# A change to a kernel

A Trainium2 kernel in raw Bass. Each change is traced through the code before it is run; then its result is given, and at the end why.

## The inputs

From the reference program:

~~~python
D_MODEL = 1024
BATCH = 1
SEQ = 512
DEPTH = 1
N_ATTN_HEADS = 8
HEAD_DIM = 64
ATTN_WIDTH = N_ATTN_HEADS * HEAD_DIM
N_CONV_GROUPS = 8
CONV_GROUP_DIM = 64
CONV_WIDTH = N_CONV_GROUPS * CONV_GROUP_DIM
CONV_KSIZE = 3
D_FF = 2816
Q_BLOCK = 128
N_SUBLAYERS = 3
N_MOD = 3
EPS = 1e-6
FFN_RES_WEIGHT = 0.5
MIX_IN_WIDTH = 3 * CONV_WIDTH + 3 * ATTN_WIDTH + 2 * D_MODEL
CHUNK = 64
PLE_DIM = 256
GMLP_GROUPS = 8
GMLP_GROUP_DIM = 128
GMLP_WIDTH = GMLP_GROUPS * GMLP_GROUP_DIM
GMLP_BLOCK = 128
FOX_HEADS = 16
FOX_HEAD_DIM = 64
FOX_WIDTH = FOX_HEADS * FOX_HEAD_DIM
CONV_WIDTH_2 = 3
N_BRANCH = 2
IN_COLS = 2 * GMLP_WIDTH + 3 * FOX_WIDTH + FOX_HEADS + N_BRANCH * D_MODEL
_drawn_inputs = setup_inputs
def setup_inputs(seed=0):
    out = dict(first_inputs(seed))
    for name, value in second_inputs(seed + 1).items():
        if name != "x":
            out[name + "_2"] = value
    return out
def setup_inputs(seed=0):
    import zlib
    import numpy as np
    out = dict(_drawn_inputs(seed))
    spreads = {}
    factors = {'norm1_g': 8.0,
     'norm2_g': 6.278,
     'b_merge': 8.0,
     'norm3_g': 45.82,
     'norm_mix_g_2': 4.313,
     'gmlp_ln_g_2': 8.0,
     'gmlp_ln_b_2': 8.0,
     'norm_ffn_g_2': 12.215,
     'conv_b_2': 12.459,
     'norm_ple_g_2': 200.0,
     'norm_final_g_2': 22.534,
     'gmlp_b_s_2': 3.014,
     'p_2': 8.0,
     'w_ple_2': 8.0,
     'w_ple_gate_2': 8.0}
    for name, (base, spread) in spreads.items():
        noise = np.random.default_rng([zlib.crc32(name.encode()), seed]).standard_normal(out[name].shape)
        drawn = base * np.exp(spread * noise) if base else spread * noise
        out[name] = __import__('jax').numpy.asarray(drawn.astype(out[name].dtype))
    for name, factor in factors.items():
        out[name] = (out[name] * factor).astype(out[name].dtype)
    return out
~~~

## The kernel

This version passes the check below. Parts that the changes do not touch are left out, as marked.

~~~python
import numpy as np
import concourse.bass as bass
import concourse.mybir as mybir
F32 = mybir.dt.float32
F32R = mybir.dt.float32r
BF16 = mybir.dt.bfloat16
OP = mybir.AluOpType
FN = mybir.ActivationFunctionType
D = 1024
S = 512
FF = 2816
KD = D // 128
NF = FF // 128
# ... lines 14 to 16 left out
PART_OF = [p for p, (_, n) in enumerate(PARTS) for _ in range(n)]
COLS = {}
NCOLS = 0
for _name, _n in [("c", 8), ("b_ada", 72), ("norm1_g", 8), ("norm2_g", 8), ("norm3_g", 8),
# ... lines 21 to 24 left out
    NCOLS += _n
SHIFT1, SCALE1, GATE1, SHIFT2, SCALE2, GATE2, SHIFT3, SCALE3, GATE3 = range(9)
MOD_ORDER = [SCALE1, SHIFT1, GATE1, SCALE2, SHIFT2, GATE2, SCALE3, SHIFT3, GATE3]
# ... lines 28 to 38 stand in the diff
def fox_fills():
    counts = []
    for p in range(1, 8):
# ... lines 42 to 45 left out
def ada_scaled(v):
    return v % 3 == 1 or v in (GATE1, GATE3)
# ... lines 48 to 51 left out
    def add(tag, ap, width=1024):
# ... lines 53 to 141 left out
    def inc(self, *event):
        self.raised += self.by
        assert self.value[event] == self.raised, (self.sem.name, event)
        return self.sem, self.by
class Signals:
    def __init__(self, nc):
        def new(name, events, by=1):
            return Signal(nc, name, list(events), by)
        tiles = range(KD)
# ... lines 151 to 157 left out
        self.ada_in = [new(f"ada_in{j}", [(i,) for i in range(j, len(PIECES), NADA)], 16)
                       for j in range(NADA)]
# ... lines 160 to 172 left out
        for n, item in enumerate(raw_fillers()):
            io[2 + n % 2].append(("raw out", *item))
        self.tmp_io = [new(f"tmp_io{j}", events, 16) for j, events in enumerate(io)]
# ... lines 176 to 181 left out
        self.zu_in = [new(f"zu_in{m}", [()], 16) for m in tiles]
        self.gate_in = [new(f"gate_in{j}", [("gb", m) for m in range(j, KD, 2)] +
                            [("ga", m) for m in range(j, KD, 2)], 16) for j in range(2)]
# ... lines 185 to 190 stand in the diff
                               ("ffn3",), ("end", 0), ("end", 1)])
        self.ple_mm = new("ple_mm", [(n,) for n in range(KD)])
# ... lines 193 to 200 left out
        self.gate_mm = new("gate_mm", [(half, m) for half in range(2) for m in tiles])
        self.c_silu = new("c_silu", [()])
# ... lines 203 to 209 stand in the diff
        self.a_hi = new("a_hi", [("ffn1", f) for f in range(NF)] + [("ep", 0, 0), ("ep", 0, 1)] +
                        [("ep", 1, 0), ("ep", 1, 1)] + [("ffn2", f) for f in range(NF)] +
# ... lines 212 to 238 left out
        self.sig = new("sig", [(half, m) for half in range(2) for m in tiles])
        self.const_v = new("const_v", [("idb",), ("mask1",), ("mask2",), ("ntri",), ("none",)])
# ... lines 241 to 255 stand in the diff
        self.resid = new("resid", [("ffn1", p, m) for p in range(3) for m in tiles] +
                         [("mix", m) for m in tiles] +
# ... lines 258 to 288 left out
        self.g_raw = new("g_raw", [(g, x) for g in tiles for x in ("bias", "gate")])
        self.g_lo = new("g_lo", [(g,) for g in tiles])
        self.ma = new("ma", [(m, x) for m in tiles for x in ("gate", "sum")])
        self.zp = new("zp", [("pad",)] + [(e, f) for f in range(NF) for e in ("gate", "up")])
        self.conv = new("conv", [(e, f, j) for f in range(NF) for e in ("gate", "up")
                                 for j in (1, 0)])
        self.e_raw = new("e_raw", [(half, m) for half in range(2) for m in tiles])
# ... lines 296 to 305 stand in the diff
        self.prob = new("prob", [(h, i) for h in range(16) for i in (3, 2, 1, 0)])
        self.zrstd = new("zrstd", [()])
# ... lines 308 to 311 left out
        self.engine = engine
        self.seen = {}
    def wait_ge(self, sem, value):
        if self.seen.get(sem.name, 0) < value:
            self.engine.wait_ge(sem, value)
            self.seen[sem.name] = value
# ... lines 318 to 321 left out
        self.at = 16512
        put = self.put
        self.UH, self.UL = put("UH", [128, KD, S], F32R), put("UL", [128, KD, S], F32R)
# ... lines 325 to 329 left out
        self.CA = put("CA", [128, KD], F32)
        self.ONE = put("ONE", [128, 8], F32)
        self.NEGHALF = put("NEGHALF", [128, 4], F32)
        self.VAR = put("VAR", [128, 16], F32)
        self.R = put("R", [128, 16], F32)
# ... lines 335 to 338 left out
        self.NTRIR = put("NTRIR", [128, 128], F32R)
        self.NONER = put("NONER", [128, 128], F32R)
# ... lines 341 to 346 left out
        at = self.at
# ... lines 348 to 350 left out
        self.TMP = put("TMP", [128, 4, S], F32)
# ... lines 352 to 354 left out
        self.H = put("H", [128, KD, S], F32)
# ... lines 356 to 365 left out
        at = self.at
# ... lines 367 to 372 left out
        put, self.at = self.put, self.arena
        self.AH1, self.AL1 = put("AH1", [128, 8, S], F32R), put("AL1", [128, 8, S], F32R)
        self.SIL1 = put("SIL1", [128, 2, S], F32)
        self.ADA = put("ADA", [128, NADA, D], F32)
# ... lines 377 to 380 left out
        put, self.at = self.put, self.h_at
# ... lines 382 to 401 left out
        put, self.at = self.put, self.arena
# ... lines 403 to 406 left out
        put, self.at = self.put, self.h_at
# ... lines 408 to 416 left out
        put, self.at = self.put, self.g_at
# ... lines 418 to 426 left out
        put, self.at = self.put, self.h_at
# ... lines 428 to 434 left out
class Weights:
# ... lines 436 to 440 left out
        self.at = {tag: c for c, (tag, _, _) in enumerate(self.order)}
# ... lines 442 to 467 left out
        mem, w = self.s.mem, self.order[c][2]
# ... lines 469 to 475 left out
    def load(self, last):
        s, on = self.s, self.s.on_sync
        while self.next_in <= min(last, self.n - 1):
            c = self.next_in
            self.next_in += 1
            _, ap, w = self.order[c]
# ... lines 482 to 484 left out
    def round(self, last):
        s, on = self.s, self.s.on_act
        while self.next_hi <= min(last, self.n - 1):
            c = self.next_hi
            self.next_hi += 1
            hi, _ = self.parts(c)
# ... lines 491 to 496 left out
        s, on = self.s, self.s.on_dve
# ... lines 498 to 509 left out
        s, on = self.s, self.s.on_pool
# ... lines 511 to 523 left out
    at = 0
# ... lines 525 to 534 left out
    tiles = range(KD)
# ... lines 536 to 539 left out
    at = 1
# ... lines 541 to 546 left out
    at = 0
# ... lines 548 to 552 left out
    at = 0
    take([0, 1], *[("fox " + kind, m) for kind, m in fox_fillers()])
    at = 2
# ... lines 556 to 564 left out
class Program(Signals):
    def __init__(self, nc, a, out):
# ... lines 567 to 570 left out
        self.on_pe, self.on_act, self.on_dve = Waiting(self.pe), Waiting(self.act), Waiting(self.dve)
        self.on_pool, self.on_sync = Waiting(self.pool), Waiting(self.sync)
        self.mem = Memory(nc)
        self.P = nc.alloc_psum_tensor("P", [128, 8, 512], F32)
        self.Z = self.P[:, 2:5, :].rearrange("p b c -> p (b c)")[:, 0:1280]
        self.W = Weights(self, a)
        self.bank = bank_plan()
        self.drained = {b: [] for b in range(8)}
# ... lines 579 to 581 left out
    def col(self, name, i=0):
        c = COLS[name][0] + i
        return self.mem.COLS[:, c:c + 1]
    def mod(self, v, m):
        return self.mem.MOD[:, v * KD + m:v * KD + m + 1]
    def mod_ready(self, v, m):
        return self.ada(PIECES.index((v, m)), "made" if ada_scaled(v) else "sum")
# ... lines 589 to 606 left out
def pe_bank(s, b):
    for e in s.drained[b]:
        s.on_pe.wait_ge(*e)
def pe_chunk(s, tag, hi, lo, n, ready, *drained):
    c, b, on = s.W.at[tag], s.bank[tag], s.on_pe
# ... lines 612 to 617 left out
        last = mm3(s.pe, s.P[:, b, :], (wh[:, cut], wl[:, cut]), (hi[:, i, :], lo[:, i, :]),
                   i == 0, i == n - 1)
    last.then_inc(*s.W.done.inc(c))
    s.drained[b] = list(drained)
def pe_group(s, tags, hi, lo, n, ready, drained, order=None):
    cs, on = [s.W.at[tag] for tag in tags], s.on_pe
    for a, i in order or [(a, i) for i in range(n) for a in range(len(tags))]:
# ... lines 625 to 631 left out
        last = mm3(s.pe, s.P[:, b, :], (wh[:, cut], wl[:, cut]), (hi[:, i, :], lo[:, i, :]),
                   i == 0, i == n - 1)
        if i == n - 1:
            last.then_inc(*s.W.done.inc(c))
            s.drained[b] = [drained(a)]
def pe_narrow(s, tag, m0, hi, lo, ready, which, drained):
    c, on = s.W.at[tag], s.on_pe
# ... lines 639 to 651 left out
    for m, b in enumerate(banks):
        s.drained[b] = [drained(m0 + m)]
def pe_tokens(s, kind, q, ready, drained):
    c, on, mem = s.W.at[(*kind, q)], s.on_pe, s.mem
    wh, wl = s.W.parts(c)
    on.wait_ge(*s.W.ready(c))
    for e in range(2):
        i = 2 * q + e
        on.wait_ge(*ready(i))
        for tb in range(4):
# ... lines 662 to 670 left out
            if i == KD - 1:
                s.drained[b] = [drained(tb)]
    last.then_inc(*s.W.done.inc(c))
def pe_sums(s, name, var, *accs):
    b = 5 if name == "start" else 7
    if s.small:
        s.on_pe.wait_ge(*s.small)
    for acc in accs:
        s.on_pe.wait_ge(*s.total(name, acc, KD - 1))
# ... lines 680 to 686 left out
def pe_row(s, r, name, drained, b=6):
    pe_bank(s, b)
    for tb in range(4):
        last = s.pe.matmul(s.P[:, b, tb * 128:(tb + 1) * 128],
                           r[:, tb:tb + 1].to_broadcast([128, 128]), s.mem.IDF[:, :],
                           start=tb == 0, stop=tb == 3, skip_group_check=True)
    last.then_inc(*s.row.inc(*name))
    s.drained[b] = [drained]
def pe_embedding(s, t, hi, lo):
# ... lines 696 to 698 left out
    s.on_pe.wait_ge(*s.W.ready(s.W.at["ple", q]))
    s.on_pe.wait_ge(*s.ep_lo(q, 1))
    pe_bank(s, b)
    for i in range(2):
        cut = slice((m * 2 + i) * 128, (m * 2 + i + 1) * 128)
        last = mm3(s.pe, s.P[:, b, :], (wh[:, cut], wl[:, cut]), (hi[:, 6 + i, :], lo[:, 6 + i, :]),
                   i == 0, i == 1)
    last.then_inc(*s.ple_mm.inc(t))
    s.drained[b] = [s.ple_raw(t)]
def pe_norm(s, name, q, hi, lo):
    mem = s.mem
    pe_embedding(s, 4 * q, hi, lo)
    pe_embedding(s, 4 * q + 1, hi, lo)
    pe_sums(s, name, s.var(name), 0)
    pe_embedding(s, 4 * q + 2, hi, lo)
# ... lines 714 to 719 stand in the diff
    on.wait_ge(*s.c_silu())
    on.wait_ge(*s.const_p("idf"))
    for m in range(KD):
        last = pe.matmul(s.P[:, 6 + m // 4, (m % 4) * 128:(m % 4 + 1) * 128],
                         mem.CA[:, m:m + 1].to_broadcast([128, 128]), mem.IDF[:, :],
# ... lines 725 to 733 stand in the diff
        todo = [(name, e, f) for f in range(f0, f0 + nf) for e in ("gate", "up")]
        if p == 0 and group:
            pe_group(s, todo[:group], mem.UH, mem.UL, KD, ready,
                     lambda a: done(*todo[a][1:]), order)
            todo = todo[group:]
        for n, tag in enumerate(todo):
            pe_chunk(s, tag, mem.UH, mem.UL, KD, ready, done(*tag[1:]))
            if name == "ffn3" and p == 0 and n == 0:
                pe_sums(s, "fox", s.var("fox"), 0)
            if name == "ffn3" and p == 0 and n == 1:
                s.on_pe.wait_ge(*s.rstd("fox"))
                pe_row(s, mem.R, ("fox",), s.rr("ffn3"))
        if back:
            pe_group(s, [(name, "down", p, m) for m in range(back)], hi, lo, nf,
                     lambda i: a_ready(f0 + i), lambda a: s.resid(name, p, a))
        for m in range(back, KD):
            pe_chunk(s, (name, "down", p, m), hi, lo, nf, lambda i: a_ready(f0 + i),
                     s.resid(name, p, m))
def first_order():
    at = {item: i for i, item in enumerate(ARRIVALS)}
# ... lines 754 to 760 stand in the diff
def pe_products(s, out, Q, K, KL, h, a, b, keys_first, start=True):
    p, e = (h // 2) % 2, h % 2
    for i, k in enumerate((K[e], KL[e])):
# ... lines 764 to 766 left out
        s.pe.matmul(out, x, y, start=start and i == 0, stop=False, skip_group_check=True)
def pe_values(s, V, name, h, hi, lo, free):
    pe, ob = s.pe, s.P[:, 7, :]
    for e in free:
        s.on_pe.wait_ge(*e)
    for j in range(4):
# ... lines 773 to 775 left out
        last = pe.matmul(ob[:, 128 * j:S], v, lo[:, of], start=False, stop=j == 3,
                         skip_group_check=True)
    last.then_inc(*s.value.inc(name, h))
def pe_mixer(s):
    pe, on, mem, Z = s.pe, s.on_pe, s.mem, s.Z
# ... lines 781 to 789 left out
    after = {"gb": lambda m: s.gb(m), "cx": lambda m: s.cx(m), "cc": lambda m: s.cv(m),
             "cb": lambda m: s.cb(m), "q": lambda m: s.qk_lo("a", 0, m),
             "k": lambda m: s.qk_lo("a", 1, m)}
    fillers = mixer_fillers()
    def fill(n=1):
        for _ in range(n):
# ... lines 796 to 801 left out
    for h in range(8):
# ... lines 803 to 812 left out
        on.wait_ge(*s.const_v("none"))
# ... lines 814 to 820 left out
        for j in range(4):
            of = slice(OFF[j], OFF[j] + WID[j])
            for part in (mem.SH, mem.SL):
                pe.matmul(Z[:, of], mem.NTRIR[:, :], part[:, of], start=False, stop=j == 3,
                          skip_group_check=True)
# ... lines 826 to 828 left out
        on.wait_ge(*s.soft_v(h, "sum lo"))
        for j in range(2):
            to = Z[:, OFF[j] + 128:OFF[j] + WID[j]]
            of = slice(OFF[j + 1] - 640, OFF[j + 1] - 640 + WID[j + 1])
            pe.matmul(to, mem.NONER[:, :], mem.RH[:, of], start=False, stop=False,
                      skip_group_check=True)
            last = pe.matmul(to, mem.NONER[:, :], mem.RL[:, of], start=False, stop=True,
                             skip_group_check=True)
# ... lines 837 to 843 left out
    for b in (2, 3, 4):
        s.drained[b] = [s.soft_a(7, "p")]
# ... lines 846 to 858 left out
def pe_fox(s):
    pe, on, mem, Z = s.pe, s.on_pe, s.mem, s.Z
    def ready(i):
        return s.u_lo("ffn2", i)
    def chunk(tag, *drained):
        pe_chunk(s, tag, mem.UH, mem.UL, KD, ready, *drained)
# ... lines 865 to 880 left out
        for _ in range(min(n, len(fillers))):
# ... lines 882 to 935 left out
        s.drained[b] = [s.zmax(15, 0), s.pt_lo(15, 2)]
    s.drained[5] = s.drained[6] = [s.pt_lo(15, 0)]
# ... lines 938 to 953 left out
        s.drained[b] = [s.g_raw(g, "bias")]
# ... lines 955 to 970 left out
def pe_last(s):
    pe, on, mem = s.pe, s.on_pe, s.mem
# ... lines 973 to 984 left out
        s.drained[b] = [s.e_raw(half, m)]
    def sums(half):
        j = end_slot(half, KD - 1)
        on.wait_ge(*s.small)
        for n, (src, e) in enumerate([(mem.SQ[:, half, :], s.total("end", half, KD - 2)),
                                      (mem.TMP[:, j, :], s.square("end", half, KD - 1))]):
            on.wait_ge(*e)
            for tb in range(2):
                last = pe.matmul(s.P[:, 7, tb:tb + 1], src[:, tb * 128:(tb + 1) * 128],
                                 mem.ONE[:, 0:1], start=n == 0 and tb == 0, stop=True,
                                 skip_group_check=True)
        last.then_inc(*s.sums.inc("end", half))
        s.small = s.var("end", half)
    def row(half):
# ... lines 999 to 1005 left out
        s.drained[6] = [s.o_row(half, KD - 1)]
# ... lines 1007 to 1057 left out
def act_square(s, name, m, src, free, acc=0, scale=1.0):
# ... lines 1059 to 1066 left out
    s.act.activation(dst, src, FN.Square, scale=scale).then_inc(*s.square.inc(name, acc, m))
def act_ple(s, t, free):
    s.on_act.wait_ge(*s.ple_mm(t))
    s.on_act.wait_ge(*free)
    s.act.activation(s.mem.TMP[:, t % 4, :], s.psum("ple", t), FN.Copy).then_inc(
        *s.ple_raw.inc(t))
def act_embedding(s, q, hi, PT, free):
    for i in range(2):
# ... lines 1075 to 1077 left out
        s.act.activation(hi[:, 6 + i, :], PT[:, i, :], FN.Copy).then_inc(*s.a_hi.inc("ep", q, i))
def act_norm(s, name, q, shift):
# ... lines 1080 to 1083 left out
    for i in range(KD):
        s.on_act.wait_ge(*s.scaled(name, i))
        s.on_act.wait_ge(*s.mod_ready(shift, i))
        s.on_act.wait_ge(*s.W.done(s.W.at[("ffn1", "up", NF - 1) if q == 0 else
                                          ("mix out", KD - 1)]))
        s.act.activation(s.mem.UH[:, i, :], s.mem.TMP[:, (i + 3) % 4, :], FN.Identity,
                         bias=s.mod(shift, i)).then_inc(*s.u_hi.inc(name, i))
def act_start(s):
    act, on, mem = s.act, s.on_act, s.mem
    c0 = COLS["c"][0]
    on.wait_ge(*s.cols_in())
    act.activation(mem.CA[:, :], mem.COLS[:, c0:c0 + KD], FN.Silu).then_inc(*s.c_silu.inc())
    for m in range(KD):
        on.wait_ge(*s.x_in[m // 2]())
        act_square(s, "start", m, mem.H[:, m, :], None)
    s.W.round(1)
    for m in range(KD):
        x = mem.TMP[:, m % 4, :]
# ... lines 1102 to 1111 stand in the diff
                   FN.Copy).then_inc(*s.c_all.inc())
    s.W.round(5)
def act_glu(s, name, e, f, hi, SIL, free):
    act, on = s.act, s.on_act
# ... lines 1116 to 1129 left out
    act.activation(hi[:, f - PARTS[p][0], :], SIL[:, f % 2, :], FN.Copy).then_inc(
        *s.a_hi.inc(name, f))
def act_first(s):
    mem, W = s.mem, s.W
# ... lines 1134 to 1158 left out
    act, on = s.act, s.on_act
# ... lines 1160 to 1164 left out
        last = act.activation(X[rows, p % 2, :], src[rows, :], FN.Copy, scale=scale)
# ... lines 1166 to 1168 left out
def act_head_out(s, e, h, hi, VT, free):
    act, on = s.act, s.on_act
# ... lines 1171 to 1173 left out
    act.activation(VT[rows, :], s.P[other, 7, :], FN.Copy).then_inc(*s.o_x.inc(e, h))
    on.wait_ge(*s.o_sum(e, h))
    act.activation(hi[rows, h // 2, :], VT[rows, :], FN.Copy).then_inc(*s.o_hi.inc(e, h))
def act_mixer(s):
    act, on, mem, W, Z = s.act, s.on_act, s.mem, s.W, s.Z
    act_norm(s, "ffn1", 0, SHIFT2)
    def v_evac(tb):
        src = s.psum("mix v", tb)
        hi, _ = value_parts(mem.V1, tb, 0)
# ... lines 1183 to 1185 left out
        act.activation(hi, by_head(src), FN.Copy).then_inc(*s.v_hi.inc("mix v", tb))
    def ga_evac(m):
# ... lines 1188 to 1190 left out
        act.activation(mem.GA[:, m, :], s.psum("mix ga", m), FN.Sigmoid,
                       bias=s.col("b_merge", m)).then_inc(*s.ga.inc(m))
# ... lines 1193 to 1196 left out
    def evac(kind, m):
        if kind in ("q", "k"):
            qk_evac(int(kind == "k"), m)
        elif kind == "gb":
# ... lines 1201 to 1207 left out
            act.activation(mem.TMP[:, 2 + m % 2, :], s.psum("mix gb", m), FN.Copy).then_inc(
                *s.gb.inc(m))
        elif kind == "cx":
# ... lines 1211 to 1213 left out
            act.activation(mem.CX[:, :], s.psum("mix cx", m), FN.Copy).then_inc(*s.cx.inc(m))
# ... lines 1215 to 1246 left out
        for _ in range(k):
# ... lines 1248 to 1251 left out
    for h in range(8):
        T = mem.T1
# ... lines 1254 to 1277 left out
        act.activation(x, x, FN.Sigmoid, bias=s.col("b_merge", 8 + m)).then_inc(*s.gbs.inc(m))
# ... lines 1279 to 1308 left out
    mem, W, on = s.mem, s.W, s.on_act
# ... lines 1310 to 1332 left out
    on, h = s.on_act, s.mem.H[:, m, :]
# ... lines 1334 to 1340 left out
def act_fox(s):
    act, on, mem, W = s.act, s.on_act, s.mem, s.W
    def v_evac(half, tb):
        src, r = s.psum("fox v", half, tb), mem.R[:, 4 + tb:5 + tb]
        hi, _ = value_parts(mem.V2, tb, half * 512)
# ... lines 1346 to 1349 left out
        act.activation(hi, by_head(src), FN.Copy, scale=r).then_inc(
            *s.v_hi.inc("fox v", half, tb))
# ... lines 1352 to 1383 left out
        for _ in range(min(k, len(fillers) - n)):
# ... lines 1385 to 1399 left out
        for j, bank, at, n in TURNED:
# ... lines 1401 to 1481 left out
def act_third(s):
    act, on, mem, W = s.act, s.on_act, s.mem, s.W
    def tap(e, f):
# ... lines 1485 to 1489 left out
        act.activation(mem.Y[:, n % 8, :], mem.ZP[:, n % 3, 2:S + 2], FN.Identity,
                       scale=s.col("conv_w_2", 4 * NF + i),
                       bias=s.col("conv_b_2", i)).then_inc(*s.tap.inc(e, f))
# ... lines 1493 to 1496 left out
    def upper(f):
# ... lines 1498 to 1501 left out
        act.activation(mem.AH3[:, f - PARTS[p][0], :], mem.Y[:, (2 * f + 1) % 8, :],
                       FN.Copy).then_inc(*s.a_hi.inc("ffn3", f))
    def out(m):
# ... lines 1505 to 1507 left out
        act.activation(mem.UH[:, m, :], x, FN.Copy, scale=s.col("norm_ple_g", m)).then_inc(
            *s.u_hi.inc("ffn3", m))
        act_square(s, "ffn3", m, x, s.sums("fox", 0))
    for p, (f0, nf) in enumerate(PARTS):
        for f in range(f0, f0 + nf + 1):
# ... lines 1513 to 1519 left out
            if f < f0 + nf:
                W.round(W.at["ffn3", "up", f] + 3)
                if f == 0:
                    on.wait_ge(*s.row("fox"))
                    on.wait_ge(*s.raw("zu", KD - 1))
                    act.activation(mem.RR[:, :], s.P[:, 6, :], FN.Copy).then_inc(
# ... lines 1526 to 1534 left out
def act_last(s):
    act, on, mem, W = s.act, s.on_act, s.mem, s.W
# ... lines 1537 to 1551 left out
    for n in range(18):
# ... lines 1553 to 1555 left out
        if n == 1:
            on.wait_ge(*s.row("ffn3"))
            on.wait_ge(*s.zp("up", NF - 1))
            act.activation(mem.RR[:, :], s.P[:, 6, :], FN.Copy).then_inc(*s.rr.inc("end"))
# ... lines 1560 to 1571 left out
def dve_total(s, name, m, acc=0):
    mem, on = s.mem, s.on_dve
    if m == 0:
        return
    slot, _ = square_slot(s, name, acc, m)
    on.wait_ge(*s.square(name, acc, m))
    if m > 1:
        on.wait_ge(*s.total(name, acc, m - 1))
    s.dve.tensor_tensor(mem.SQ[:, acc, :], mem.SQ[:, acc, :], mem.TMP[:, slot, :],
# ... lines 1581 to 1590 stand in the diff
            c = s.P[:, 6:8, :].rearrange("p a b -> p (a b)")
        else:
            on.wait_ge(*s.c_all())
            c = mem.CB[:, :]
        dve.tensor_tensor_reduce(piece, piece, c, 1.0, s.col("b_ada", v * KD + m), OP.mult,
                                 OP.add, mod).then_inc(*s.ada.inc(i, "sum"))
        if not ada_scaled(v):
            continue
        on.wait_ge(*s.ada(i, "sum"))
        if v % 3 == 1:
            g = s.col(("norm1_g", "norm2_g", "norm3_g")[v // 3], m)
            dve.tensor_scalar(mod, mod, 1.0, g, OP.add, OP.mult).then_inc(*s.ada.inc(i, "made"))
        else:
            dve.tensor_scalar(mod, mod, 0.5, None, OP.mult).then_inc(*s.ada.inc(i, "made"))
# ... lines 1605 to 1611 left out
def dve_start(s):
    dve, on, mem = s.dve, s.on_dve, s.mem
    s.next_ada = 0
    on.wait_ge(*s.const_p("idf"))
    dve.tensor_copy(mem.IDB[:, :], mem.IDF[:, :]).then_inc(*s.const_v.inc("idb"))
    on.wait_ge(*s.const_p("m1"))
    dve.tensor_copy(mem.MASK1[:, :], mem.TMP[:, 0, 0:128]).then_inc(*s.const_v.inc("mask1"))
    on.wait_ge(*s.const_p("m2"))
    dve.tensor_copy(mem.MASK2[:, :], mem.TMP[:, 2, 0:128]).then_inc(*s.const_v.inc("mask2"))
    dve.tensor_copy(mem.NTRIR[:, :], mem.NTRI).then_inc(*s.const_v.inc("ntri"))
    dve.tensor_copy(mem.NONER[:, :], mem.NONE).then_inc(*s.const_v.inc("none"))
    for m in range(1, KD):
# ... lines 1624 to 1644 stand in the diff
                      OP.mult).then_inc(*s.fgm.inc())
def dve_glu(s, name, e, f, hi, lo, SIL):
    dve, on = s.dve, s.on_dve
# ... lines 1648 to 1655 left out
    dve.tensor_tensor(lo[:, j, :], x, hi[:, j, :].bitcast(F32), OP.subtract).then_inc(
        *s.a_lo.inc(name, f))
def dve_down(s, name, p, m, gate, before):
# ... lines 1659 to 1661 left out
    s.on_dve.wait_ge(*s.mod_ready(gate, m))
# ... lines 1663 to 1665 left out
    mem, W = s.mem, s.W
# ... lines 1667 to 1694 left out
def dve_norm(s, name, q, scale, shift, before):
    dve, on, mem = s.dve, s.on_dve, s.mem
    dve_var(s, name, before)
    s.W.low(s.W.at["ple", q] + 3)
    def product(i):
# ... lines 1700 to 1704 left out
        else:
            on.wait_ge(*s.total(name, 0, 4))
        on.wait_ge(*(s.resid("ffn1", 2, i) if q == 0 else s.resid("mix", i)))
        on.wait_ge(*s.mod_ready(scale, i))
        dve.scalar_tensor_tensor(mem.TMP[:, (i + 3) % 4, :], mem.H[:, i, :], s.mod(scale, i),
                                 s.P[:, 6, :], OP.mult, OP.mult).then_inc(*s.scaled.inc(name, i))
    def lower(i):
        on.wait_ge(*s.scaled(name, i))
        on.wait_ge(*s.u_hi(name, i))
        on.wait_ge(*s.mod_ready(shift, i))
        dve.scalar_tensor_tensor(mem.UL[:, i, :], mem.TMP[:, (i + 3) % 4, :], s.mod(shift, i),
                                 mem.UH[:, i, :].bitcast(F32), OP.add, OP.subtract).then_inc(
# ... lines 1717 to 1735 left out
def dve_head_out(s, e, h, hi, lo, VT):
    dve, on = s.dve, s.on_dve
    rows, _ = head_rows(h)
    on.wait_ge(*s.o_x(e, h))
    dve.tensor_tensor(VT[rows, :], VT[rows, :], s.P[rows, 7, :], OP.add).then_inc(
# ... lines 1741 to 1743 left out
    dve.tensor_tensor(lo[rows, h // 2, :], VT[rows, :], hi[rows, h // 2, :].bitcast(F32),
                      OP.subtract).then_inc(*s.o_lo.inc(e, h))
def dve_mixer(s):
    dve, on, mem, W, Z = s.dve, s.on_dve, s.mem, s.W, s.Z
# ... lines 1748 to 1805 left out
        for _ in range(k):
# ... lines 1807 to 1810 left out
    for h in range(8):
        T = mem.T1
# ... lines 1813 to 1872 left out
    mem, W, on, dve = s.mem, s.W, s.on_dve, s.dve
# ... lines 1874 to 1904 left out
def dve_fox(s):
    dve, on, mem, W, Z = s.dve, s.on_dve, s.mem, s.W, s.Z
    V, R = mem.VAR, mem.R
# ... lines 1908 to 2005 left out
        for _ in range(min(k, len(fillers) - n)):
# ... lines 2007 to 2029 left out
        for j, bank, at, w in TURNED:
# ... lines 2031 to 2062 left out
    def normalise(tb):
        if tb == 0:
            on.wait_ge(*s.bn(1, 3))
            for i in range(4):
                last = dve.bn_aggr(MV[:, i, 0:2], ST[:, i, :])
            last.then_inc(*s.bn.inc("aggr"))
            on.wait_ge(*s.bn("aggr"))
            dve.tensor_scalar(MV[:, :, 2:3], MV[:, :, 1:2], EPS, None, OP.add).then_inc(
                *s.bn.inc("eps"))
        z = mem.ZV[:, tb, :]
        on.wait_ge(*s.zrstd())
        on.wait_ge(*s.lg_in())
        dve.scalar_tensor_tensor(z, z, MV[:, tb, 0:1], mem.LG, OP.subtract, OP.mult).then_inc(
            *s.zv_n.inc(tb, 0))
        on.wait_ge(*s.zv_n(tb, 0))
        on.wait_ge(*s.lb_in())
        dve.scalar_tensor_tensor(z, z, MV[:, tb, 3:4], mem.LB, OP.mult, OP.add).then_inc(
            *s.zv_n.inc(tb, 1))
# ... lines 2081 to 2087 left out
    def mixed(g):
        y = mem.TMP[:, g % 4, :]
        bias = mem.BS[:, g, :].unsqueeze(1).to_broadcast([128, 4, 128])
# ... lines 2091 to 2128 left out
        dve.tensor_tensor(x, x, mem.MB[:, m, :], OP.add).then_inc(*s.ma.inc(m, "sum"))
# ... lines 2130 to 2150 left out
    mem, on = s.mem, s.on_dve
# ... lines 2152 to 2157 left out
def dve_third(s):
    dve, on, mem, W = s.dve, s.on_dve, s.mem, s.W
    on.wait_ge(*W.done(W.at["fox out", KD - 1]))
    for i in range(3):
        last = dve.memset(mem.ZP[:, i, 0:2], 0.0)
# ... lines 2163 to 2183 left out
    def down(p, m):
# ... lines 2185 to 2187 left out
        if p == 0:
            on.wait_ge(*s.u_hi("fox", m))
# ... lines 2190 to 2212 left out
def dve_last(s):
    dve, on, mem, W = s.dve, s.on_dve, s.mem, s.W
    def total(half, m):
        if m in (0, KD - 1):
            return
        on.wait_ge(*s.square("end", half, m))
        if m > 1:
            on.wait_ge(*s.total("end", half, m - 1))
        dve.tensor_tensor(mem.SQ[:, half, 0:256], mem.SQ[:, half, 0:256],
                          mem.TMP[:, end_slot(half, m), 0:256], OP.add).then_inc(
                              *s.total.inc("end", half, m))
    def add(half, m):
# ... lines 2225 to 2230 left out
        on.wait_ge(*s.u_hi("ffn3", m))
# ... lines 2232 to 2244 left out
    def last(half, m0):
        hs = slice(256 * half, 256 * half + 256)
        for m in (m0, m0 + 1):
            on.wait_ge(*s.row("end", half))
            on.wait_ge(*s.x_end(half, m))
            dve.scalar_tensor_tensor(mem.Y[:, m, hs], mem.X[:, m, hs], s.col("norm_final_g", m),
                                     s.P[:, 6, 0:256], OP.mult, OP.mult).then_inc(
# ... lines 2252 to 2278 left out
def pool_power(s, out, in_, *name):
    s.pool.tensor_tensor(out, in_, s.mem.NEGHALF[:, 0:out.shape[1]], OP.pow).then_inc(
        *s.rstd.inc(*name))
def pool_start(s):
    pool, on, mem = s.pool, s.on_pool, s.mem
    for x, v in ((mem.ONE[:, :], 1.0), (mem.NEGHALF[:, :], -0.5), (mem.NONE, -1.0),
                 (mem.IDF[:, :], 1.0), (mem.TMP[:, 1, 0:128], 0.0)):
        pool.memset(x, v)
    pool.memset(mem.VAR[:, :], 1.0).then_inc(*s.const_p.inc("ones"))
    on.wait_ge(*s.const_p("ones"))
    for name, out, in_, op, fill, cols, cm in (
            ("idf", mem.IDF[:, :], mem.IDF[:, :], OP.is_equal, 0.0, 1, -1),
            ("ntri", mem.NTRI, mem.NONE, OP.is_ge, 0.0, -1, 1),
            ("m1", mem.TMP[:, 0, 0:128], mem.TMP[:, 1, 0:128], OP.is_gt, FAR, 1, -1),
            ("m2", mem.TMP[:, 2, 0:128], mem.TMP[:, 1, 0:128], OP.is_ge, FAR, -1, 1)):
# ... lines 2294 to 2307 stand in the diff
    for i in range(2):
        s.on_pool.wait_ge(*s.a_hi("ep", q, i))
        s.pool.tensor_tensor(lo[:, 6 + i, :], PT[:, i, :], hi[:, 6 + i, :].bitcast(F32),
                             OP.subtract).then_inc(*s.ep_lo.inc(q, i))
def pool_norm(s, name, before):
    s.on_pool.wait_ge(*s.var(name))
    s.on_pool.wait_ge(*s.row(before))
    pool_power(s, s.mem.R[:, 0:4], s.mem.VAR[:, 0:4], name)
# ... lines 2316 to 2319 left out
    pool, on, mem, W = s.pool, s.on_pool, s.mem, s.W
# ... lines 2321 to 2333 left out
def pool_fox(s):
    pool, on, mem, W = s.pool, s.on_pool, s.mem, s.W
# ... lines 2336 to 2357 left out
    pool.tensor_tensor(mem.MV[:, :, 3:4], mem.MV[:, :, 2:3], mem.NEGHALF[:, :].unsqueeze(2),
                       OP.pow).then_inc(*s.zrstd.inc())
    pool_norm(s, "fox", "ffn2")
def pool_third(s):
    pool, on, mem, W = s.pool, s.on_pool, s.mem, s.W
# ... lines 2363 to 2367 left out
    def lower(f):
# ... lines 2369 to 2371 left out
        pool.tensor_tensor(mem.AL3[:, j, :], mem.Y[:, (2 * f + 1) % 8, :],
                           mem.AH3[:, j, :].bitcast(F32), OP.subtract).then_inc(*s.a_lo_p.inc(f))
# ... lines 2374 to 2394 left out
def sync_modulation(s, last):
    while s.ada_at <= min(last, len(PIECES) - 1):
# ... lines 2397 to 2399 left out
        if i >= NADA:
            s.on_sync.wait_ge(*s.ada(i - NADA, "sum"))
        s.sync.dma_start(s.mem.ADA[:, i % NADA, :], s.a["w_ada"][v * KD + m]).then_inc(
# ... lines 2403 to 2407 left out
def sync_first(s):
    sync, on, mem, W = s.sync, s.on_sync, s.mem, s.W
    s.ada_at = 0
    sync.dma_start(mem.COLS[:, :], s.a["cols"]).then_inc(*s.cols_in.inc())
    for q in range(4):
        sync.dma_start(mem.H[:, 2 * q:2 * q + 2, :], s.a["x"][:, 2 * q:2 * q + 2, :]).then_inc(
# ... lines 2414 to 2450 left out
    sync, on, mem, W = s.sync, s.on_sync, s.mem, s.W
# ... lines 2452 to 2494 left out
def sync_fox(s):
    sync, on, mem, W = s.sync, s.on_sync, s.mem, s.W
# ... lines 2497 to 2522 left out
        for _ in range(min(k, len(fillers) - n)):
# ... lines 2524 to 2544 left out
    for m in range(KD):
        if m in (2, 4, 6):
            W.load(W.at["gmlp v", 0, m // 2] + 7)
        on.wait_ge(*s.tmp_io[2 + raws.index(("zu", m)) % 2]("raw out", "zu", m))
# ... lines 2549 to 2579 left out
def sync_last(s):
    sync, on, mem, W = s.sync, s.on_sync, s.mem, s.W
    W.load(W.n - 1)
    def fetch(n):
# ... lines 2584 to 2587 left out
        else:
            on.wait_ge(*W.done(W.at["fox out", KD - 1]))
            on.wait_ge(*s.ma(KD - 1, "sum"))
# ... lines 2591 to 2619 left out
def layout(v):
# ... lines 2621 to 2625 left out
    def packed_narrow(w, per):
        k, n = w.shape
        t = w.reshape(k // 128, 128, n // 128 // per, per, 128).transpose(2, 1, 3, 0, 4)
        return np.ascontiguousarray(t).reshape(n // 128 // per, 128, per * k)
    def packed_rows(w):
        k, n = w.shape
        t = w.reshape(k // 256, 2, 128, n // 512, 512).transpose(3, 0, 2, 1, 4)
        return np.ascontiguousarray(t).reshape(n // 512 * (k // 256), 128, 1024)
    def feature(x):
        return np.ascontiguousarray(x.T.reshape(x.shape[1] // 128, 128, x.shape[0]).transpose(
            1, 0, 2))
    cols = np.zeros((128, NCOLS), np.float32)
    for name, (c, n) in COLS.items():
        if name == "b_f":
            cols[0:16, c] = v["b_f_2"][0]
            continue
# ... lines 2642 to 2647 stand in the diff
    w_mix = v["w_mix_in"][0]
    return {
# ... lines 2650 to 2656 stand in the diff
        "w_mix_v": packed_rows(w_mix[:, 2560:3072]),
        "w_mix": packed(np.concatenate([w_mix[:, :2560], w_mix[:, 3072:]], axis=1)),
        "w_conv_out": packed_narrow(v["w_conv_out"][0], 2),
# ... lines 2660 to 2665 left out
        "w_in": packed(np.concatenate([w_in[:, 0:1024], w_in[:, 2048:4096], w_in[:, 5136:]],
# ... lines 2667 to 2690 left out
~~~

## The check

Each version is built for the chip and then run in the instruction-level simulator with its race detector on. The run must end, and the outputs must be finite and agree with the reference within bounds. A version can fail by a data race, a semaphore race, a deadlock, NaN or inf, wrong values, a read of memory that it has not written, or a refusal by the build. The simulator fills memory that was never written with NaN and refuses most reads of bytes that still belong to an earlier tile.

## Change 1, to the kernel above

~~~diff
--- before.py
+++ after.py
@@ -28,11 +28,14 @@
 PIECES = [(v, m) for m in range(KD) for v in (SCALE1, SHIFT1)] + \
     [(v, m) for v in MOD_ORDER[2:] for m in range(KD)]
 NADA = 6
+ON_PE = (1, 3)
+MADE = [0, 2, 1, 3] + list(range(4, len(PIECES)))
 ON_POOL = ("fox q", "fox k", "fox ga", "fox gb", "fox zu")
 HALF_ON_POOL = ("ple gate", "mix q", "mix k", "mix cx", "mix cc", "mix cb", "mix gb")
 OFF = [0, 640, 1024, 512]
 WID = [512, 384, 256, 128]
 TURNED = [(2, 4, 1024, 256), (1, 6, 512, 512), (0, 5, 0, 512)]
+WARM = 64
 HEAD_FILL = [4, 4, 4, 4, 4, 4, 3, 3]
 ARRIVALS = [("w", 0), ("m", 0), ("w", 1), ("w", 2), ("m", 1), ("w", 3), ("m", 2), ("w", 4),
             ("m", 3), ("m", 4), ("m", 5), ("m", 6), ("m", 7)]
@@ -185,6 +188,7 @@
         self.ple_in = [new(f"ple_in{j}", [(n,) for n in range(j, 16, 3)], 16) for j in range(3)]
         self.out_done = new("out_done", [(half, m) for half in range(2) for m in (0, 2, 4, 6)], 16)
         self.c_row = new("c_row", [()])
+        self.ada_mm = new("ada_mm", [(i,) for i in ON_PE])
         self.sums = new("sums", [("start", 0), ("ffn1", 0), ("mix", 0), ("ffn2", 0), ("ffn2", 1),
                                  ("fox", 0), ("ffn3", 0), ("end", 0), ("end", 1)])
         self.row = new("row", [("start",), ("ffn1",), ("mix",), ("fox1",), ("ffn2",), ("fox",),
@@ -203,7 +207,7 @@
         self.c_all = new("c_all", [()])
         self.square = new("square", squares + [("end", half, m) for half in range(2)
                                                for m in tiles])
-        self.u_raw = new("u_raw", [(m,) for m in tiles])
+        self.u_raw = new("u_raw", [(m,) for m in tiles[1:]])
         self.u_hi = new("u_hi", [(e, m) for e in ("start", "ffn1", "mix", "ffn2", "fox", "ffn3")
                                  for m in tiles])
         self.silu = new("silu", hidden)
@@ -241,15 +245,16 @@
         self.total = new("total", [e for e in squares if e[2]] +
                          [("end", half, m) for half in range(2) for m in range(1, KD - 1)])
         ada = []
-        for i, (v, m) in enumerate(PIECES):
+        for i in MADE:
             ada.append((i, "sum"))
-            if ada_scaled(v):
+            if ada_scaled(PIECES[i][0]):
                 ada.append((i, "made"))
         self.ada = new("ada", ada)
         self.var = new("var", [("start",), ("ffn1",), ("mix",), ("ffn2", 0), ("ffn2", 1),
                                ("ffn2", 2), ("ffn2", 3), ("ffn2", 4), ("ffn2", 5), ("fox",),
                                ("ffn3",), ("end", 0), ("end", 1)])
         self.normal = new("normal", [(m,) for m in tiles])
+        self.u_lo_first = new("u_lo_first", [()])
         self.fgm = new("fgm", [()])
         self.glu = new("glu", hidden)
         self.a_lo = new("a_lo", hidden)
@@ -296,10 +301,11 @@
         self.e_ple = new("e_ple", [(half, m) for half in range(2) for m in tiles])
         self.x_end = new("x_end", [(half, m) for half in range(2) for m in tiles])
         self.o_row = new("o_row", [(half, m) for half in range(2) for m in tiles])
-        self.const_p = new("const_p", [("ones",), ("idf",), ("ntri",), ("m1",), ("m2",)])
+        self.const_p = new("const_p", [("ones",), ("idf",), ("ntri",), ("m1",), ("m2",),
+                                       ("power",)])
         self.rstd = new("rstd", [("start",), ("ffn1",), ("mix",), ("ffn2", 0), ("ffn2", 1),
                                  ("fox",), ("ffn3",), ("end", 0), ("end", 1)])
-        self.u_lo_p = new("u_lo_p", [(m,) for m in tiles])
+        self.u_lo_p = new("u_lo_p", [(m,) for m in tiles[1:]])
         self.ep_lo = new("ep_lo", [(q, i) for q in range(2) for i in range(2)])
         self.merged = new("merged", [(m,) for m in tiles])
         self.kl_zero = new("kl_zero", [("a",), ("b",)])
@@ -714,6 +720,14 @@
     s.on_pe.wait_ge(*s.rstd(name))
     pe_row(s, mem.R, (name,), s.scaled(name, KD - 1))
     pe_embedding(s, 4 * q + 3, hi, lo)
+def pe_modulation(s, j):
+    i, mem = ON_PE[j], s.mem
+    s.on_pe.wait_ge(*s.ada_in[i % NADA](i))
+    for k in range(KD):
+        last = s.pe.matmul(s.P[:, 4, j:j + 1], mem.ADA[:, i % NADA, k * 128:(k + 1) * 128],
+                           mem.CA[:, k:k + 1], start=k == 0, stop=k == KD - 1,
+                           skip_group_check=True)
+    last.then_inc(*s.ada_mm.inc(i))
 def pe_start(s):
     pe, on, mem = s.pe, s.on_pe, s.mem
     s.small = None
@@ -725,9 +739,16 @@
                          start=m % 4 == 0, stop=m % 4 == 3, skip_group_check=True)
     last.then_inc(*s.c_row.inc())
     s.drained[6] = [s.c_all(), s.ada(15, "sum")]
+    on.wait_ge(*s.const_v("none"))
+    for _ in range(WARM):
+        pe.matmul(s.P[:, 0, 0:128], mem.NTRIR[:, :], mem.NONER[:, :], start=True, stop=True,
+                  skip_group_check=True)
     pe_sums(s, "start", s.c_all(), 0)
+    pe_modulation(s, 0)
     on.wait_ge(*s.rstd("start"))
     pe_row(s, mem.R, ("start",), s.normal(KD - 1), 5)
+    pe_modulation(s, 1)
+    s.drained[4] = [s.ada(ON_PE[-1], "sum")]
 def pe_ffn(s, name, hi, lo, ready, a_ready, done, group, back, order=None):
     mem = s.mem
     for p, (f0, nf) in enumerate(PARTS):
@@ -754,7 +775,7 @@
     return sorted([(c, m) for c in range(5) for m in range(KD)],
                   key=lambda x: (max(at["w", x[0]], at["m", x[1]]), x))
 def pe_first(s):
-    pe_ffn(s, "ffn1", s.mem.AH1, s.mem.AL1, lambda i: s.u_lo_p(i),
+    pe_ffn(s, "ffn1", s.mem.AH1, s.mem.AL1, lambda i: s.u_lo_p(i) if i else s.u_lo_first(),
            lambda f: s.a_lo("ffn1", f),
            lambda e, f: (s.silu if e == "gate" else s.glu)("ffn1", f), 5, 0, first_order())
     pe_norm(s, "ffn1", 0, s.mem.AH1, s.mem.AL1)
@@ -1102,10 +1123,14 @@
         on.wait_ge(*s.normal(m))
         on.wait_ge(*s.mod_ready(SCALE1, m))
         on.wait_ge(*s.mod_ready(SHIFT1, m))
-        act.activation(x, x, FN.Identity, scale=s.mod(SCALE1, m),
-                       bias=s.mod(SHIFT1, m)).then_inc(*s.u_raw.inc(m))
-        on.wait_ge(*s.u_raw(m))
-        act.activation(mem.UH[:, m, :], x, FN.Copy).then_inc(*s.u_hi.inc("start", m))
+        if m:
+            act.activation(x, x, FN.Identity, scale=s.mod(SCALE1, m),
+                           bias=s.mod(SHIFT1, m)).then_inc(*s.u_raw.inc(m))
+            on.wait_ge(*s.u_raw(m))
+            act.activation(mem.UH[:, m, :], x, FN.Copy).then_inc(*s.u_hi.inc("start", m))
+        else:
+            act.activation(mem.UH[:, m, :], x, FN.Identity,
+                           bias=s.mod(SHIFT1, m)).then_inc(*s.u_hi.inc("start", m))
         s.W.round(min(m + 2, 4))
     on.wait_ge(*s.c_row())
     act.activation(mem.CB[:, :].rearrange("p (a b) -> p a b", a=2), s.P[:, 6:8, :],
@@ -1581,10 +1606,17 @@
                         OP.add).then_inc(*s.total.inc(name, acc, m))
 def dve_modulation(s, n):
     dve, on, mem = s.dve, s.on_dve, s.mem
-    for i in range(s.next_ada, min(s.next_ada + n, len(PIECES))):
-        s.next_ada = i + 1
+    for at in range(s.next_ada, min(s.next_ada + n, len(PIECES))):
+        s.next_ada = at + 1
+        i = MADE[at]
         v, m = PIECES[i]
         piece, mod = mem.ADA[:, i % NADA, :], s.mod(v, m)
+        if i in ON_PE:
+            on.wait_ge(*s.ada_mm(i))
+            j = ON_PE.index(i)
+            dve.tensor_tensor(mod, s.P[:, 4, j:j + 1], s.col("b_ada", v * KD + m),
+                              OP.add).then_inc(*s.ada.inc(i, "sum"))
+            continue
         on.wait_ge(*s.ada_in[i % NADA](i))
         if i < 2 * KD:
             on.wait_ge(*s.c_row())
@@ -1624,21 +1656,32 @@
         dve_total(s, "start", m)
     dve_modulation(s, 1)
     dve_var(s, "start", None)
-    dve_modulation(s, 1)
     s.W.low(0)
-    dve_modulation(s, 1)
+    dve_modulation(s, 2)
     def normalise(m):
         on.wait_ge(*s.row("start"))
         on.wait_ge(*s.x_in[m // 2]())
-        on.wait_ge(*(s.total("start", 0, (5, 6, 7, 4)[m]) if m < 4 else s.u_lo_p(m - 4)))
-        dve.tensor_tensor(mem.TMP[:, m % 4, :], mem.H[:, m, :], s.P[:, 5, :], OP.mult).then_inc(
-            *s.normal.inc(m))
+        on.wait_ge(*(s.total("start", 0, (5, 6, 7, 4)[m]) if m < 4 else
+                     s.u_lo_p(m - 4) if m > 4 else s.u_lo_first()))
+        if m:
+            dve.tensor_tensor(mem.TMP[:, m % 4, :], mem.H[:, m, :], s.P[:, 5, :],
+                              OP.mult).then_inc(*s.normal.inc(m))
+        else:
+            on.wait_ge(*s.mod_ready(SCALE1, m))
+            dve.scalar_tensor_tensor(mem.TMP[:, m, :], mem.H[:, m, :], s.mod(SCALE1, m),
+                                     s.P[:, 5, :], OP.mult, OP.mult).then_inc(*s.normal.inc(m))
     normalise(0)
-    for m in range(KD):
-        if m:
-            dve_modulation(s, min(2, 2 * KD - s.next_ada))
-        if m + 1 < KD:
-            normalise(m + 1)
+    normalise(1)
+    on.wait_ge(*s.normal(0))
+    on.wait_ge(*s.mod_ready(SHIFT1, 0))
+    on.wait_ge(*s.u_hi("start", 0))
+    dve.scalar_tensor_tensor(mem.UL[:, 0, :], mem.TMP[:, 0, :], s.mod(SHIFT1, 0),
+                             mem.UH[:, 0, :].bitcast(F32), OP.add, OP.subtract).then_inc(
+                                 *s.u_lo_first.inc())
+    dve_modulation(s, 1)
+    for m in range(2, KD):
+        normalise(m)
+        dve_modulation(s, 2)
     g, n = COLS["final_g"][0], COLS["norm_mix_g"][0]
     on.wait_ge(*s.cols_in())
     dve.tensor_tensor(mem.FGM[:, :], mem.COLS[:, g:g + KD], mem.COLS[:, n:n + KD],
@@ -2294,14 +2337,18 @@
         pool.affine_select(out=out, in_=in_, compare_op=op, fill=fill, base=0,
                            pattern=[[cols, 128]], channel_multiplier=cm).then_inc(
                                *s.const_p.inc(name))
+    pool.tensor_tensor(mem.R[:, 12:16], mem.VAR[:, 12:16], mem.NEGHALF[:, :], OP.pow).then_inc(
+        *s.const_p.inc("power"))
     on.wait_ge(*s.var("start"))
     pool_power(s, mem.R[:, 0:4], mem.VAR[:, 0:4], "start")
     s.W.low_pool(1)
     for m in range(KD):
-        on.wait_ge(*s.u_raw(m))
-        on.wait_ge(*s.u_hi("start", m))
-        pool.tensor_tensor(mem.UL[:, m, :], mem.TMP[:, m % 4, :], mem.UH[:, m, :].bitcast(F32),
-                           OP.subtract).then_inc(*s.u_lo_p.inc(m))
+        if m:
+            on.wait_ge(*s.u_raw(m))
+            on.wait_ge(*s.u_hi("start", m))
+            pool.tensor_tensor(mem.UL[:, m, :], mem.TMP[:, m % 4, :],
+                               mem.UH[:, m, :].bitcast(F32), OP.subtract).then_inc(
+                                   *s.u_lo_p.inc(m))
         s.W.low_pool(min(m + 2, 4))
     s.W.low_pool(5)
 def pool_embedding(s, q, hi, lo, PT):
@@ -2642,6 +2689,11 @@
         key = {"norm_mix_g": "norm_mix_g_2", "norm_ffn_g": "norm_ffn_g_2",
                "norm_ple_g": "norm_ple_g_2", "norm_final_g": "norm_final_g_2"}.get(name, name)
         cols[:, c:c + n] = np.asarray(v[key]).reshape(n, 128).T
+    w_ada = np.ascontiguousarray(v["w_ada"][0].T).reshape(9 * KD, 128, D)
+    for i in ON_PE:
+        r = PIECES[i][0] * KD + PIECES[i][1]
+        w_ada[r] = v["w_ada"][0][:, r * 128:(r + 1) * 128].reshape(KD, 128, 128).transpose(
+            1, 0, 2).reshape(128, D)
     w_in = v["w_in_2"][0]
     f = np.zeros((D, 128), np.float32)
     f[:, 0:16] = w_in[:, 5120:5136]
@@ -2650,7 +2702,7 @@
         "x": feature(v["x"][0]),
         "p": feature(v["p_2"][0, 0]),
         "cols": cols,
-        "w_ada": np.ascontiguousarray(v["w_ada"][0].T).reshape(9 * KD, 128, D),
+        "w_ada": w_ada,
         "w_ple": packed_narrow(v["w_ple_2"][0], 4),
         "w_gu1": packed(v["ffn1_w_gu"][0]),
         "w_down1": packed(v["ffn1_w_down"][0]),
~~~

### Trace

1. The diff, hunk by hunk.
   - Constants `ON_PE = (1, 3)`, `MADE`, `WARM`.
   - `ada_mm` added (two events). `u_raw` and `u_lo_p` lose event 0. `ada` is renumbered in `MADE` order. `u_lo_first` and `const_p("power")` are new.
   - `pe_modulation(j)` writes `P[:, 4, j:j+1]` from an ADA slot and `CA`.
   - `pe_start` gains 64 matmuls into bank 0 and two modulation calls, one before and one after `pe_row(..., 5)`; `drained[4]` is set.
   - `pe_first` waits `u_lo_first` for tile 0.
   - ACT makes `UH[:, 0]` directly from TMP slot 0 plus the shift.
   - `dve_modulation` walks `MADE`, with a branch that reads bank 4.
   - `dve_start` reorders `normalise`, folds the scale into tile 0 and writes `UL[:, 0]`.
   - Pool does a spare power into `R[:, 12:16]` and skips tile 0.
   - `layout` repacks two rows of `w_ada`.

2. Piece numbering. `PIECES` starts (SCALE1,0), (SHIFT1,0), (SCALE1,1), (SHIFT1,1), so pieces 1 and 3 are shifts. `ada_scaled(SHIFT1)` has v = 0, which is neither 1 modulo 3 nor a listed gate, so no "made" event exists and the `continue` skips none. Values are 0 sum 1, 0 made 2, 2 sum 3, 2 made 4, 1 sum 5, 3 sum 6, then pieces from 4 in order. DVE increments in the same order, as `inc` asserts.

3. Is the new product right? `w_ada[r]` becomes [p, k*128+c] = w[k*128+p, r*128+c]. `CA[p, k]` is silu of c at k*128+p. With `lhsT` the 128-column cut and `rhs` one column, the output at partition c is the sum over k and p. The bias is `b_ada` at v*8+m, equal to r. The values agree. Whether `v` holds numpy arrays is decided in left-out lines; a transposed numpy view would be copied and be writable.

4. ADA slot reuse. `sync_modulation` loads piece 7 into slot 1 after `ada(1, "sum")`, now value 5, which follows `ada_mm(1)`; PE has finished reading. Piece 9 waits for value 6 likewise. Both pieces are below `NADA`, so their own loads wait for no earlier piece. Slot reuse closes.

5. The warm matmuls. `on.wait_ge(*s.const_v("none"))` is value 5, after the NTRIR and NONER copies. Bank 0 has no reader yet, and PE's first chunk there starts afresh behind them in the PE order. Nothing is left open in bank 0.

6. Can the DVE order deadlock? `dve_modulation(1)` does piece 0; after `dve_var`, `dve_modulation(2)` does 2 and 1. Piece 1 needs `ada_mm(1)`, issued after `pe_sums`, which needs only the totals. PE next waits `rstd("start")`, fed by Pool from `var`, already issued. `normalise(0)` and `(1)` follow, then `u_hi("start", 0)`, for which ACT needs pieces 0 and 1. Piece 3 then needs the second PE call, behind the row. For m = 2 pieces 4 and 5 run, and for m = 7 pieces 14 and 15, ending at 16 as before. `normalise(5)` waits `u_lo_p(1)`, whose pieces 2 and 3 are done; `normalise(7)` waits `u_lo_p(3)`, whose pieces 6 and 7 ran at m = 3. No cycle.

7. Tile 0. TMP slot 0 becomes H times (1+s)g times the row. ACT adds the shift into UH; DVE adds the same shift and subtracts UH after `u_hi`. `normalise(4)` waits `u_lo_first`, which follows ACT's read through `u_hi`. PE's `ready(0)` is `u_lo_first`, covering both halves. The slot-0 square is guarded by total 5 as earlier. Closed.

8. Pool's spare power reads `VAR[:, 12:16]`, set to 1.0 behind `const_p("ones")`, and `NEGHALF`. Its event follows m2 in the declared order. No printed start instruction touches `R[:, 12:16]` at that time.

9. Bank 4 between the two calls: what orders the second call's writes against DVE's read from the first? DVE reads `s.P[:, 4, j:j + 1]` with j = 0 for piece 1. PE writes column 1 of bank 4 in `pe_modulation(s, 1)`. Between those, PE waits only `rstd("start")`, whatever `pe_bank(s, 5)` asks, and `ada_in[3](3)`. `rstd` comes from Pool's power after `var("start")`, which DVE signals in `dve_var`. DVE runs `s.W.low(0)`, piece 2 and its scaling, and only then piece 1's read. So `rstd` precedes that read in DVE's program and says nothing about it. `ada_in[3](3)` is a first load with no dependency on DVE. `drained[5]` is not yet set when that `pe_bank(s, 5)` runs. `drained[4]` is set only after the second call, and `pe_modulation` never calls `pe_bank`.

10. Do distinct columns save it? The Trainium skill's PSUM page says a TensorE write and a VectorE read in one bank and quadrant collide even at disjoint columns, and that guards go by bank and quadrant. Both accesses cover all four quadrants of bank 4. The overlap is plausible in time: after `var`, DVE has a lowering pass and a 1024-wide reduce ahead of its read, while PE has Pool's small power, four row matmuls and then eight fp32 matmuls.

11. The converse pair: DVE's read of column 1 waits `ada_mm(3)`, and the next PE user of bank 4 waits `ada(3, "sum")` through `drained[4]`. That side is ordered. The second `start=True` clears only bits, so column 0 keeps its data and the values stay right.

12. Weighing. Arithmetic, slots, event order and progress hold on the printed lines. One pair is unordered on every schedule: PE's second modulation write against DVE's read of piece 1 in bank 4. The bytes differ, so a detector that judges by address alone would let it through, while one that judges by bank reports it. The forecast is a PSUM bank conflict, with a clean pass as the alternative.

Verdict before the run: it fails with a data race (chance of passing: 40 in 100).

### Result

The version failed with a data race.

~~~text
PsumBankConflict: PSUM bank conflict (core 0): PE WRITE(P) and the earlier DVE READ(P) both use PSUM bank 4, partitions 0-31, and nothing orders them: the earlier instruction is DVE instruction #21 and engine PE is only synchronized with DVE instructions through #16.
Prior Instruction I-13256 : DVE TensorTensor wait:S[ada_mm]>=1 out=[dt.float32@MOD_55_set:[[72, 128], [1, 1]]] in=[dt.float32@P_set+2048:[[4096, 128], [1, 1]], dt.float32@COLS_54_set+8:[[349, 128], [1, 1]]] op=AluOpType.add  update:S[ada]++1
Current Instruction I-229 :  PE Matmult wait:S[ada_in3]>=16 out=[dt.float32@P_set+2049:[[4096, 128], [1, 1]]] in=[dt.float32@CA_57_set:[[8, 128], [1, 1]], dt.float32@ADA_80_set+3072:[[6144, 128], [1, 128]]] start_tensor_calc=True stop_tensor_calc=False tile_size=(128, 128) tile_position=(0, 0) 
~~~

## Trying a fix

Step 9 found it. DVE #21, adding piece 1 from bank 4 column 0, is the prior read; the PE Matmult waiting `ada_in3` is the write. PE knows DVE only through #16. The second call needs `ada(1, "sum")`, already signalled by that read.

~~~diff
--- before.py
+++ after.py
@@ -748,4 +748,5 @@
     on.wait_ge(*s.rstd("start"))
     pe_row(s, mem.R, ("start",), s.normal(KD - 1), 5)
+    on.wait_ge(*s.ada(ON_PE[0], "sum"))
     pe_modulation(s, 1)
     s.drained[4] = [s.ada(ON_PE[-1], "sum")]
~~~

PE now waits for `ada` value 5, raised by the very DVE read in the message, before it writes bank 4 again. No cycle arises: DVE reaches piece 1 through `ada_mm(1)`, issued before the wait, and needs neither the start row nor the second product for it. The next user of bank 4 is covered by `drained[4]`. The remaining risk is a later fault that the early stop hid, such as in tile 0 or the values. Chance of passing: 88 in 100.

The patched version passed the check.

The run confirms that one wait ends the conflict and the check passes; the patched version was not run on a chip. The patch cures the fault: the second product follows DVE's read of piece 1. It gives up their overlap, along with overlap with DVE work ahead of that read. By the bank rule, a separate bank for piece 3 that is free at that time would also remove this pair; the bank plan is left out. The forecast's cover through `drained[4]` rests on left-out lines.

## Why change 1 failed

The rule that decides the case is by bank, not by address: the Trainium skill's PSUM page guards PSUM by bank and 32-partition quadrant, disjoint columns included. Before the change `pe_start` wrote nothing to bank 4, and DVE made both pieces itself.

A chip would be harmed if the accesses overlap in time: that page gives `PSUM_COLLISION`, status 1004 and wrong data in colliding reads. Whether they overlap on a chip was not tried.

The trace in hindsight. The forecast was right. Steps 9 and 10 decided it: step 9 found the unordered pair, and step 10 applied the bank rule despite distinct columns.

The result settles step 12's doubt whether the detector judges by address or by bank: it judges by bank.

Step 3 rested on left-out lines for the type of `v`, step 5 for which tag first takes bank 0, and step 11 for the `pe_bank` wait of the next user of bank 4. The patched version keeps the warm matmuls, the repacked rows and the tile 0 path, and the check accepts them there.

To carry over. When a change has TensorE write into a PSUM bank that VectorE or ScalarE also reads or writes in the same 32-partition quadrant, check that some wait orders every such pair of accesses, whichever comes first and even at different columns. Here each later write had to follow each earlier read. A wait on an event that the reading engine raised before that read does not order the write after it.
